# A change to a kernel

A Trainium2 kernel in raw Bass. Each change is traced through the code before it is run; then its result is given, and at the end why.

## The inputs

From the reference program:

~~~python
D_MODEL = 1024
BATCH = 1
SEQ = 1024
DEPTH = 2
N_META = 16
CONV_WIDTH = 4
NORM_EPS = 1e-6
RG_WIDTH = 2 * D_MODEL
RG_BLOCK = 256
RG_BLOCKS = RG_WIDTH // RG_BLOCK
RG_C = 8.0
DN_HEAD_DIM = 128
DN_QK_HEADS = D_MODEL // DN_HEAD_DIM
DN_V_HEADS = 2 * DN_QK_HEADS
DN_QK_WIDTH = DN_QK_HEADS * DN_HEAD_DIM
DN_V_WIDTH = DN_V_HEADS * DN_HEAD_DIM
DN_CONV_CH = 2 * DN_QK_WIDTH + DN_V_WIDTH
DN_PROJ = DN_CONV_CH + DN_V_WIDTH + 4 * DN_V_HEADS
CHUNK = 64
N_A_LAYERS = (DEPTH + 1) // 2
N_B_LAYERS = DEPTH // 2
kernel_name = "hybrid_rglru_gdn_meta_encoder"
_drawn_inputs = setup_inputs
def setup_inputs(seed: int = 0) -> dict:
    key = jax.random.key(seed)
    ks = jax.random.split(key, 16)
    nrm = jax.random.normal
    f32 = jnp.float32
    a0 = jax.random.uniform(ks[8], (N_A_LAYERS, 2, RG_WIDTH), f32, 0.9, 0.999)
    dt = jax.random.uniform(ks[13], (N_B_LAYERS, 2, DN_V_HEADS), f32, 0.001, 0.1)
    return {
        "x": nrm(ks[0], (BATCH, SEQ, D_MODEL), f32),
        "meta_tokens": nrm(ks[1], (N_META, D_MODEL), f32),
        "norm_w": 1.0 + 0.1 * nrm(ks[2], (DEPTH, 2, D_MODEL), f32),
        "rg_w_in": nrm(ks[3], (N_A_LAYERS, D_MODEL, 2 * RG_WIDTH), f32) * D_MODEL ** -0.5,
        "rg_conv_w": nrm(ks[4], (N_A_LAYERS, CONV_WIDTH, RG_WIDTH), f32) * CONV_WIDTH ** -0.5,
        "rg_conv_b": 0.01 * nrm(ks[5], (N_A_LAYERS, RG_WIDTH), f32),
        "rg_gate_w": nrm(ks[6], (N_A_LAYERS, 2, 2, RG_BLOCKS, RG_BLOCK, RG_BLOCK), f32) * RG_BLOCK ** -0.5,
        "rg_gate_b": 0.1 * nrm(ks[7], (N_A_LAYERS, 2, 2, RG_BLOCKS, RG_BLOCK), f32),
        "rg_lambda": jnp.log(a0) - jnp.log1p(-a0),
        "rg_w_out": nrm(ks[9], (N_A_LAYERS, RG_WIDTH, D_MODEL), f32) * RG_WIDTH ** -0.5,
        "dn_w_in": nrm(ks[10], (N_B_LAYERS, D_MODEL, DN_PROJ), f32) * D_MODEL ** -0.5,
        "dn_conv_w": nrm(ks[11], (N_B_LAYERS, CONV_WIDTH, DN_CONV_CH), f32) * CONV_WIDTH ** -0.5,
        "dn_a_log": jnp.log(jax.random.uniform(ks[12], (N_B_LAYERS, 2, DN_V_HEADS), f32, 1.0, 16.0)),
        "dn_dt_bias": jnp.log(jnp.expm1(dt)),
        "dn_norm_w": 1.0 + 0.1 * nrm(ks[14], (N_B_LAYERS, DN_HEAD_DIM), f32),
        "dn_w_out": nrm(ks[15], (N_B_LAYERS, DN_V_WIDTH, D_MODEL), f32) * DN_V_WIDTH ** -0.5,
    }
def setup_inputs(seed=0):
    import zlib
    import numpy as np
    out = dict(_drawn_inputs(seed))
    spreads = {}
    factors = {}
    for name, (base, spread) in spreads.items():
        noise = np.random.default_rng([zlib.crc32(name.encode()), seed]).standard_normal(out[name].shape)
        drawn = base * np.exp(spread * noise) if base else spread * noise
        out[name] = __import__('jax').numpy.asarray(drawn.astype(out[name].dtype))
    for name, factor in factors.items():
        out[name] = (out[name] * factor).astype(out[name].dtype)
    return out
~~~

## The kernel

This version passes the check below. Parts that the changes do not touch are left out, as marked.

~~~python
import math
from contextlib import ExitStack
import numpy as np
import concourse.bass as bass
from concourse import mybir
F32 = mybir.dt.float32
F32R = mybir.dt.float32r
ALU = mybir.AluOpType
ACT = mybir.ActivationFunctionType
P = 128
D = 1024
KT = D // P
SEQ, META = 1024, 16
T = SEQ + META
CH = 104
NC = T // CH
PIECES = [(0, 416), (416, 416), (832, 208)]
# ... lines 18 to 21 left out
QK_HEADS = 8
V_HEADS = 16
EPS = 1e-6
LEVELS = 7
# ... lines 26 to 29 left out
class Phase(ExitStack):
# ... lines 31 to 34 left out
    def semaphore(self, name):
        self.sems.append(self.enter_context(self.nc.semaphore(name)))
# ... lines 37 to 63 left out
    def __init__(self, sem, per=0, start=1):
        self.sem, self.per, self.start = sem, per, start
    def at(self, n, k):
        return n * self.per + (self.start + k)
# ... lines 68 to 76 left out
        ps = top.enter_context(nc.psum_tensor("ps", [P, 8, 512], F32))
        c = {
            "ident": sb(top, "ident", [P, P]),
            "ones": sb(top, "ones", [P, P]),
            "upto": sb(top, "upto", [CH, 2, CH]),
            "after": sb(top, "after", [CH, 2, CH]),
# ... lines 83 to 116 left out
def setup(nc, sb, ps, c, x, meta_tokens, norm_w, rg_conv_w, rg_conv_b, rg_gate_b, rg_lambda,
          dn_conv_w, dn_norm_w, h_dram):
    with Phase(nc) as s:
# ... lines 120 to 122 left out
        sem = lambda n: s.semaphore(n)
# ... lines 124 to 217 left out
        def _(e):
            for k in range(NC):
                e.wait_ge(row_t, k + 1)
                src = ps[:, 2 * (k % 2):2 * (k % 2) + 2, 0:4 * CH].rearrange("p a (b t) -> p a b t", t=CH)
                dst = ht[:, :, k * CH:(k + 1) * CH].rearrange("p (a b) t -> p a b t", b=4)
# ... lines 223 to 241 left out
        sem = lambda n: s.semaphore(n)
# ... lines 243 to 276 left out
def norms(nc, sb, ps, c, tag, h_dram, y_dram, post, pre, yhi, ylo, out=None):
    par = c["par"]
    with Phase(nc) as s:
        ht = sb(s, tag + "_h", [P, KT, T])
        yt = sb(s, tag + "_y", [P, KT, T]) if y_dram is not None else None
        sq = sb(s, tag + "_sq", [P, 2, T])
        rn = sb(s, tag + "_rn", [P, 2, T])
        tmp = sb(s, tag + "_tmp", [P, 2, T])
        orow = sb(s, tag + "_orow", [CH, 2, D])
        sem = lambda n: s.semaphore(tag + n)
        h_in = [sem(f"h_in{k}") for k in range(KT)]
        y_in = [sem(f"y_in{k}") for k in range(KT)]
        squared, summed, ln_done, rn_done = sem("squared"), sem("summed"), sem("ln"), sem("rn")
# ... lines 290 to 292 left out
        turned, row_done, out_done = sem("turned"), sem("row_done"), [sem("out0"), sem("out1")]
# ... lines 294 to 317 left out
        def _(e):
            for r, src in enumerate(rounds):
# ... lines 320 to 331 left out
                for i, (t0, tn) in enumerate(PIECES):
                    e.activation(rn[:, r, t0:t0 + tn], ps[:, 3 * r + i, 0:tn], ACT.Sqrt,
                                 scale=1.0 / D, bias=c["eps"][:, 0:1]).then_inc(ln_done, 1)
# ... lines 335 to 396 left out
class Weights:
# ... lines 398 to 406 left out
        self.split = s.counter(tag + "_w_split", per, 2)
# ... lines 408 to 410 left out
        for view, src in pairs:
            e.dma_start(view(self.raw[:, j % 2, :]), src).then_inc(self.loaded[j % 2].sem, 16)
    def split_unit(self, e, n, j, tile, used):
        slot = j % 2
        e.wait_ge(self.loaded[slot].sem, self.loaded[slot].at(n, 16 * sum(self.parts[slot:j + 1:2])))
        e.wait_ge(tile.sem, tile.at(n, used))
        hold(e, self.passed)
        e.tensor_copy(self.hi[:, slot, :], self.raw[:, slot, :]).then_inc(self.hi_done.sem, 1)
        e.wait_ge(self.hi_done.sem, self.hi_done.at(n, j + 1))
        e.tensor_tensor(self.lo[:, slot, :], self.raw[:, slot, :], self.hi[:, slot, :], ALU.subtract) \
            .then_inc(self.split.sem, 1)
def project(e, ps, bank, wt, blocks, moving, first=True, last=True):
    end = len(blocks) - 1
    for k, ((slot, col), (mhi, mlo)) in enumerate(zip(blocks, moving)):
        whi, wlo = wt.hi[:, slot, col:col + P], wt.lo[:, slot, col:col + P]
        for i, (t0, tn) in enumerate(PIECES):
            o = ps[:, bank + i, 0:tn]
            e.matmul(o, whi, mhi[:, t0:t0 + tn], start=(first and k == 0), stop=False)
            e.matmul(o, whi, mlo[:, t0:t0 + tn], start=False, stop=False)
            ins = e.matmul(o, wlo, mhi[:, t0:t0 + tn], start=False, stop=(last and k == end))
    return ins
def halves(ps, bank, row):
    yield ps[:, bank:bank + 2, 0:416], row[:, 0:832].rearrange("p (a t) -> p a t", a=2)
    yield ps[:, bank + 2, 0:208], row[:, 832:T]
def conv_taps(e, acc, xpad, weight, sem, n, base):
    for j in (1, 2, 3):
        e.scalar_tensor_tensor(acc, xpad[:, j:j + T], weight(j), acc, ALU.mult, ALU.add) \
            .then_inc(sem.sem, 1)
        e.wait_ge(sem.sem, sem.at(n, base + j))
def rg_loop(nc, sb, ps, c, yhi, ylo, w_in, gate_w, o_dram):
    with Phase(nc) as s:
        wt = Weights(nc, sb, s, "rg", (1, 1, 1, 1, 2, 2))
        xpad, xc = sb(s, "xpad", [P, 2, T + 4]), sb(s, "xc", [P, 2, T])
        xhi, xlo = sb(s, "xhi", [P, 2, T], F32R), sb(s, "xlo", [P, 2, T], F32R)
        zs = sb(s, "zs", [P, 2, T])
# ... lines 446 to 450 left out
        S = lambda name, per=0, start=1: s.counter("rg_" + name, per, start)
        tile = S("tile", 12, 5)
        apar_done, dpar_done, pad_done = S("apar", 5), S("dpar", 1), S("pad")
        x_out, tap0, taps = S("x_out", 4), S("tap0", 2), S("taps", 6)
        xhi_done, xlo_done = S("xhi", 2), S("xlo", 2)
        z_tanh, z_out = S("z_tanh", 4), S("z_out", 4)
# ... lines 457 to 465 left out
        def _(e):
# ... lines 467 to 473 left out
            def turn(n, first):
                for j, off in enumerate((0, P, W, W + P)):
                    wt.load(e, n, j, (lambda r: r.rearrange("p (k m) -> p k m", k=KT),
                                      cols[:, :, bass.ds(n * 256 + off, P)]))
                if not first:
                    store(n, 1)
                for d in range(2):
                    src = gate_w[0, d].rearrange("g n (t p) m -> p g (n t) m", p=P)
                    wt.load(e, n, 4 + d, *[
                        (lambda r, g=g: r.rearrange("p (g t m) -> p g t m", g=2, t=2)[:, g],
                         src[:, g, bass.ds(n * 2, 2), :]) for g in range(2)])
# ... lines 485 to 503 left out
        def _(e):
            rows = [(yhi[:, k, :], ylo[:, k, :]) for k in range(KT)]
            with e.Fori(0, RG_BLOCKS) as n:
                for j in range(4):
                    e.wait_ge(wt.split.sem, wt.split.at(n, j + 1))
                    if j < 2:
                        e.wait_ge(gate_out.sem, gate_out.at(n, 2 * j - 2))
                    else:
                        e.wait_ge(x_out.sem, x_out.at(n, 2 * j - 2))
# ... lines 513 to 515 left out
                conv = [(xhi[:, i, :], xlo[:, i, :]) for i in range(2)]
                for q in range(8):
                    d, g, t = q // 4, q // 2 % 2, q % 2
                    if q % 4 == 0:
                        e.wait_ge(wt.split.sem, wt.split.at(n, 5 + d))
                    if q < 2:
                        e.wait_ge(z_out.sem, z_out.at(n, 2 * q + 2))
                    else:
                        e.wait_ge(gate_out.sem, gate_out.at(n, 2 * q - 2))
                    project(e, ps, 3 * (q % 2), wt, [(d, g * 512 + i * 256 + t * P) for i in range(2)],
                            conv).then_inc(tile.sem, 1)
        @block.scalar
        def _(e):
# ... lines 529 to 531 left out
            with e.Fori(0, RG_BLOCKS) as n:
# ... lines 533 to 543 left out
                for t in range(2):
                    e.wait_ge(tile.sem, tile.at(n, t + 1))
                    e.wait_ge(taps.sem, taps.at(n, 0))
                    for src, dst in halves(ps, 3 * t, xpad[:, t, 1:T + 1]):
                        e.activation(dst, src, ACT.Copy).then_inc(x_out.sem, 1)
                    e.wait_ge(x_out.sem, x_out.at(n, 2 * t + 2))
# ... lines 550 to 553 left out
                for t in range(2):
                    e.wait_ge(tile.sem, tile.at(n, t + 3))
                    e.wait_ge(odone.sem, odone.at(n, 0))
                    for src, dst in halves(ps, 3 * t, zs[:, t, :]):
                        e.activation(dst, src, ACT.Tanh, scale=0.5).then_inc(z_tanh.sem, 1)
                    e.wait_ge(taps.sem, taps.at(n, 3 * t + 3))
                    e.activation(xhi[:, t, :], xc[:, t, :], ACT.Copy).then_inc(xhi_done.sem, 1)
# ... lines 561 to 589 left out
        def _(e):
            with e.Fori(0, RG_BLOCKS) as n:
# ... lines 592 to 598 left out
                for t in range(2):
                    e.wait_ge(z_tanh.sem, z_tanh.at(n, 2 * t + 2))
                    for src, dst in halves(ps, 3 * t, zs[:, t, :]):
                        e.scalar_tensor_tensor(dst, dst, 1.0, src, ALU.add, ALU.mult) \
                            .then_inc(z_out.sem, 1)
# ... lines 604 to 629 left out
def out_projection(nc, sb, ps, tag, w_out, o_dram, y_dram):
    with Phase(nc) as s:
        ohi, olo = sb(s, tag + "_ohi", [P, WT, T], F32R), sb(s, tag + "_olo", [P, WT, T], F32R)
        oraw = sb(s, tag + "_oraw", [P, 2, T])
        wt = Weights(nc, sb, s, tag, (1, 1, 1, 1))
        yo = sb(s, tag + "_yo", [P, 2, T])
        S = lambda name, per=0, start=1: s.counter(tag + "_" + name, per, start)
# ... lines 637 to 658 left out
        def _(e):
# ... lines 660 to 668 left out
            e.activation(ohi[:, WT - 1, :], oraw[:, 1, :], ACT.Copy).then_inc(hi_done.sem, 1)
            with e.Fori(0, KT // 2) as n:
                for t in range(2):
                    e.wait_ge(step.sem, step.at(n, 4))
                    e.wait_ge(stored[t].sem, stored[t].at(n, 0))
                    for src, dst in halves(ps, 3 * t, yo[:, t, :]):
                        e.activation(dst, src, ACT.Copy).then_inc(y_out.sem, 1)
# ... lines 676 to 687 left out
        def _(e):
            def turn(n, first):
                e.wait_ge(y_out.sem, y_out.at(n, 0))
                for j in range(4):
                    e.wait_ge(wt.split.sem, wt.split.at(n, j + 1))
                    for i in range(OPU):
                        k = OPU * j + i
                        if first:
                            e.wait_ge(lo_done.sem, lo_done.at(0, k + 1))
                        for t in range(2):
                            ins = project(e, ps, 3 * t, wt, [(j % 2, i * 2 * P + t * P)],
                                          [(ohi[:, k, :], olo[:, k, :])], k == 0, k == WT - 1)
                    ins.then_inc(step.sem, 1)
# ... lines 701 to 703 left out
def dn_tables(nc, sb, ps, c, t, yhi, ylo, w_in, a_log, dt_bias, rows_dram):
# ... lines 705 to 707 left out
    with Phase(nc) as s:
# ... lines 709 to 715 left out
        sem = lambda n: s.semaphore("ab_" + n)
        w_load, c_load, w_hi, w_lo, ab, act, dve = (sem(n) for n in
                                                   ("w_load", "c_load", "w_hi", "w_lo", "ab", "act", "dve"))
        sp, sums, tabs, row_t, row_out, stored, gdone = (sem(n) for n in
# ... lines 720 to 739 left out
        def _(e):
# ... lines 741 to 756 left out
            ins.then_inc(sums, 1)
# ... lines 758 to 768 left out
        def _(e):
            e.wait_ge(dve, 2)
            for k0, k1 in ((0, 8), (8, NC)):
                src = ps[0:CH, k0 // 8, 0:(k1 - k0) * AB].rearrange("p (k m) -> p k m", m=AB)
                e.activation(btok[:, k0:k1, :], src[:, :, HD:AB], ACT.Tanh, scale=0.5).then_inc(act, 1)
            e.activation(ex[:, :, :], xa[:, :, :], ACT.Abs).then_inc(act, 1)
            e.wait_ge(act, 3)
            e.activation(ex[:, :, :], ex[:, :, :], ACT.Exp, scale=-1.0).then_inc(act, 1)
# ... lines 777 to 779 left out
            e.wait_ge(sums, 1)
# ... lines 781 to 789 left out
            for i in range(2):
                e.wait_ge(row_t, i + 1)
                for b, (t0, tn) in enumerate(PIECES):
                    e.activation(rows[:, i, t0:t0 + tn], ps[0:HD, 5 + b, 0:tn], ACT.Copy).then_inc(row_out, 1)
# ... lines 794 to 820 left out
def dn_loop(nc, sb, ps, c, tabs, yhi, ylo, w_in, rows_dram, o_dram):
    PAIRS = NC // 2
    VO = 4 * P
    with Phase(nc) as s:
        wt = Weights(nc, sb, s, "dn", (1,) * 6)
        qk = sb(s, "qk", [P, 2, T])
        vo = sb(s, "vo", [P, 2, T])
        vrow, krow = sb(s, "vrow", [CH, NC, 2, P]), sb(s, "krow", [CH, NC, P])
        zs = sb(s, "dzs", [P, 2, T])
        m4 = 4 * CH
# ... lines 831 to 834 left out
        xx = wlo[:, 0:2 * m4].rearrange("p (b m i) -> p b m i", **shape)
        xt = wlo[:, 2 * m4:4 * m4].rearrange("p (b m i) -> p b m i", **shape)
# ... lines 837 to 848 left out
        sq, rn = part(P, 2, T), part(P, 2, T)
        used[0] = 0
        gm = part(CH, 2, 2, 2, CH)
        ee, lg, tb = (part(CH, 2, 4, CH) for _ in range(3))
        nh, qkt = part(CH, 4, 4, CH), part(CH, 4, 4, CH)
        qd, bring = part(P, 2, 4, CH), part(CH, 2, 4, CH)
        kt, st = part(CH, 2, 4, P), part(P, 2, 4, P)
        rr, vn = part(CH, 4, P), part(CH, 4, P)
        head = {k: sb(s, "head_" + k, [P if k == "gt" else CH, 2, NC, 2]) for k in ("g", "eg", "tail", "gt", "beta")}
        dpar = sb(s, "dn_dpar", [P, 4, 4])
        S = lambda name, per=0, start=1: s.counter("dn_" + name, per, start)
        tile = S("tile", 6, 2)
        pad_done, heads = S("pad", 1), S("heads", 5)
# ... lines 862 to 876 stand in the diff
        scaled, gated = S("scaled", 2), S("gated", 2)
        o_out = [S("o_out0", 16, 16), S("o_out1", 16, 16)]
        block = s.block()
        par = c["par"]
        chunk = lambda st_, d: (st_ if d == 0 else NC - 1 - st_)
# ... lines 882 to 885 left out
        dsts = (qk[:, 0, :], qk[:, 1, :], vo[:, 0, :], vo[:, 1, :])
        def nth(st_, i, k):
            return st_ // 2 * 2 * k + 2 * i + st_ % 2 + 1
        def schedule(e, n, pre, first, level, state):
            for p in range(-1, PAIRS + 1):
                for l in range(LEVELS + 1):
                    if 0 <= p < PAIRS:
# ... lines 893 to 903 left out
        def _(e):
            cols = w_in[0].rearrange("(k p) m -> p k m", p=P)
            rows = [rows_dram[i].rearrange("(d h) t -> d h t", d=2) for i in range(2)]
            def load(n, j):
                wt.load(e, n, j, (lambda r: r.rearrange("p (k m) -> p k m", k=KT),
                                  cols[:, :, bass.ds(n * MUL[j] + OFF[j], P)]))
            def rows_of(n, i, ring, sems, free, per, st_):
                b = st_ % 2
                if st_ < 2:
                    e.wait_ge(normed.sem, normed.at(n, 2))
                else:
                    e.wait_ge(free.sem, free.at(n, per * (st_ - 1)))
                hold(e, s.passed)
                for d in range(2):
                    src = rows[i][d][bass.ds(n * 2, 2), cs(st_, d)]
                    e.dma_start(ring[:, b, 2 * d:2 * d + 2, :],
                                src.partition_broadcast(P if i == 0 else CH)).then_inc(sems[b].sem, 16)
            def turn(n, last):
                for j in range(2, 6):
                    load(n, j)
# ... lines 924 to 934 stand in the diff
                    e.wait_ge(gated.sem, gated.at(n, r + 1))
                    hold(e, s.passed)
                    e.dma_start(o_dram.rearrange("a p t -> p a t")[:, bass.ds(n * 2 + r, 1), :],
                                vo[:, r:r + 1, :]).then_inc(o_out[r].sem, 16)
            load(0, 0), load(0, 1)
            with e.Fori(0, QK_HEADS - 1) as n:
                turn(n, False)
            turn(QK_HEADS - 1, True)
            for r in range(2):
                e.wait_ge(o_out[r].sem, o_out[r].at(QK_HEADS, 0))
        @block.gpsimd
# ... lines 946 to 957 stand in the diff
                hold(e, s.passed)
                e.memset(st[:, 0, :, :], 0.0).then_inc(s_init.sem, 1)
                eye = c["ident"][0:CH, 0:CH].unsqueeze(1).to_broadcast([CH, 4, CH])
                def pre(st_, l):
                    b, q4 = st_ % 2, st_ % 4
                    if l == 0:
                        if st_ >= 2:
                            e.wait_ge(dmat.sem, dmat.at(n, st_ - 1))
                        e.tensor_tensor(D4(lg[:, b, :, :]),
# ... lines 967 to 973 stand in the diff
                    e.tensor_tensor(nh[:, q4, :, :], nh[:, q4, :, :], bring[:, b, :, :], ALU.mult) \
                        .then_inc(nt_done.sem, 1)
                    e.wait_ge(nt_done.sem, nt_done.at(n, 2 * st_ + 1))
                    if st_ >= 4:
                        e.wait_ge(pm.sem, pm.at(n, nth(st_ - 4, 6, 8)))
                    e.tensor_tensor(nhr[:, q4, :, :], nh[:, q4, :, :], eye, ALU.add).then_inc(nt_done.sem, 1)
                    e.wait_ge(nt_done.sem, nt_done.at(n, 2 * st_ + 2))
                    if st_ >= 2:
                        e.wait_ge(xtm.sem, xtm.at(n, nth(st_ - 2, 0, 7)))
# ... lines 983 to 988 left out
                def state(st_, piece):
# ... lines 990 to 992 left out
                    e.wait_ge(c_in[b].sem, c_in[b].at(n, 32 * (st_ // 2 + 1)))
                    if st_ >= 2:
                        e.wait_ge(sm.sem, sm.at(n, st_ - 1))
                    for d in range(2):
                        ins = e.tensor_tensor(qd[:, b, 2 * d:2 * d + 2, :], qd[:, b, 2 * d:2 * d + 2, :],
                                              qk[:, 1, cs(st_, d)].unsqueeze(1).to_broadcast([P, 2, CH]),
                                              ALU.mult)
                    ins.then_inc(qd_done.sem, 1)
                    for d in range(2):
                        ins = e.tensor_tensor(kt[:, b, 2 * d:2 * d + 2, :],
                                              krow[:, chunk(st_, d), :].unsqueeze(1).to_broadcast([CH, 2, P]),
                                              head["tail"][:, d, st_, :].unsqueeze(2).to_broadcast([CH, 2, P]),
# ... lines 1005 to 1072 stand in the diff
                        e.wait_ge(xev.sem, xev.at(n, nth(st_, l - 2, 6)))
                    for m in range(4):
                        o = ps[0:CH, 2 * b, m * CH:(m + 1) * CH]
                        if l < LEVELS:
                            rhs = ident_r[:, 0, :] if l == 0 else xx[:, b, m, :]
                            ins = e.matmul(o, nhr[:, q4, m, :], rhs, start=True, stop=True)
                        else:
                            e.matmul(o, nh[:, q4, m, :], xx[:, b, m, :].bitcast(F32), start=True, stop=False)
                            ins = e.matmul(o, ident_r[:, 1, :], xx[:, b, m, :], start=False, stop=True)
                    ins.then_inc(pm.sem, 1)
                def level(st_, l):
# ... lines 1084 to 1086 left out
                    xt_ = (xt1 if l == 1 else xt)[:, b]
                    e.wait_ge(pev.sem, pev.at(n, nth(st_, l, 8)))
                    if l == 1:
                        e.wait_ge(x1t_done.sem, x1t_done.at(n, st_ + 1))
# ... lines 1091 to 1097 stand in the diff
                                           pp[:, b, m, :], start=True, stop=True)
                        ins.then_inc(xm.sem, 1)
                    for m in range(4):
                        o = ps[0:CH, 2 * b + 1, m * CH:(m + 1) * CH]
                        if l == LEVELS:
                            e.matmul(o, ident_r[:, 0, :], xt_[:, m, :], start=True, stop=False)
                        ins = e.matmul(o, pp[:, b, m, :], xt_[:, m, :], start=(l < LEVELS), stop=True)
                    ins.then_inc(xtm.sem, 1)
                def state(st_, piece):
                    b, q4 = st_ % 2, st_ % 4
                    if piece == 0:
                        if st_ == 0:
                            e.wait_ge(s_init.sem, s_init.at(n, 1))
                            e.wait_ge(row_done.sem, row_done.at(n, 8))
                        else:
                            e.wait_ge(snew.sem, snew.at(n, st_))
# ... lines 1114 to 1118 left out
                    elif piece == 1:
                        e.wait_ge(r_done.sem, r_done.at(n, st_ + 1))
                        e.wait_ge(tb_done.sem, tb_done.at(n, st_ + 1))
                        for m in range(4):
                            ins = e.matmul(ps[0:CH, 7, m * P:(m + 1) * P], tb[:, b, m, :], rr[:, m, :],
                                           start=True, stop=True)
                        ins.then_inc(vm.sem, 1)
                    else:
# ... lines 1127 to 1134 left out
                        for m in range(4):
                            o = ps[:, 6, m * CH:(m + 1) * CH]
                            e.matmul(o, st[:, b, m, :], qd[:, b, m, :], start=True, stop=False)
# ... lines 1138 to 1150 stand in the diff
                e.wait_ge(pad_done.sem, pad_done.at(n, 1))
                def copy_in(j):
                    e.wait_ge(tile.sem, tile.at(n, j + 1))
                    if j >= 2:
                        e.wait_ge(taps.sem, taps.at(n, 3 * (j - 1)))
                    for src, dst in halves(ps, 3 * (j % 2), xpad[:, j % 2, 1:T + 1]):
                        e.activation(dst, src, ACT.Copy).then_inc(x_out.sem, 1)
                    e.wait_ge(x_out.sem, x_out.at(n, 2 * j + 2))
                    e.wait_ge(heads.sem, heads.at(n, 5))
                    if j >= 2:
                        e.wait_ge(o_out[j - 2].sem, o_out[j - 2].at(n, 0))
                    e.activation(dsts[j], xpad[:, j % 2, 0:T], ACT.Copy, scale=dpar[:, 0, j:j + 1]) \
                        .then_inc(tap0.sem, 1)
                def tanh(j):
                    e.wait_ge(taps.sem, taps.at(n, 3 * j + 3))
                    if j >= 2:
                        e.wait_ge(silu.sem, silu.at(n, j - 1))
# ... lines 1168 to 1174 stand in the diff
                    if g < 5:
                        dst = vrow[:, 2 * g:2 * g + 2, :, :].rearrange("p a b m -> p (a b m)")
                        e.activation(dst, ps[0:CH, 6 + g % 2, :], ACT.Copy, scale=0.5) \
                            .then_inc(row_done.sem, 1)
                    else:
                        k0, k1 = 4 * (g - 5), min(4 * (g - 4), NC)
# ... lines 1181 to 1221 stand in the diff
                        e.activation(vn[:, :, :], ps[0:CH, 7, :], ACT.Copy).then_inc(vn_done.sem, 1)
                schedule(e, n, pre, lambda *_: None, level, state)
                e.wait_ge(oacc.sem, oacc.at(n, 2 * NC))
                e.wait_ge(snew.sem, snew.at(n, NC))
# ... lines 1226 to 1232 stand in the diff
        @block.vector
        def _(e):
            with e.Fori(0, QK_HEADS) as n:
# ... lines 1236 to 1247 left out
                def conv(j):
                    e.wait_ge(tap0.sem, tap0.at(n, j + 1))
                    conv_taps(e, dsts[j], xpad[:, j % 2, :], lambda i: dpar[:, i, j:j + 1], taps, n, 3 * j)
                def silu_of(j):
                    e.wait_ge(th_done.sem, th_done.at(n, j + 1))
                    e.scalar_tensor_tensor(dsts[j], tht[:, j % 2, :], 1.0, dsts[j], ALU.add, ALU.mult) \
# ... lines 1254 to 1274 stand in the diff
                            e.wait_ge(pm.sem, pm.at(n, nth(st_ - 4, 7, 8)))
                        e.tensor_tensor(D4(nh[:, st_ % 4, :, :]),
                                        gm[:, b, :, 0, :].unsqueeze(2).to_broadcast([CH, 2, 2, CH]),
                                        D4(ee[:, b, :, :]), ALU.mult).then_inc(nb_done.sem, 1)
                    elif l == 6:
                        if st_ >= 4:
                            e.wait_ge(om.sem, om.at(n, st_ - 3))
# ... lines 1282 to 1287 stand in the diff
                    if l == 0 and st_ >= 2:
                        e.wait_ge(tb_done.sem, tb_done.at(n, st_ - 1))
                    P4 = ps[0:CH, 2 * b, 0:m4].rearrange("p (m i) -> p m i", m=4)
                    if l == LEVELS:
                        e.tensor_tensor(pp[:, b, :, :], P4,
                                        c["ident"][0:CH, 0:CH].unsqueeze(1).to_broadcast([CH, 4, CH]),
                                        ALU.add).then_inc(pev.sem, 1)
                        return
                    dst = (xx if l == 0 else pp)[:, b, :, :]
                    e.tensor_tensor(D4(dst), D4(P4),
                                    c["level_mask"][:, l, :, 0:CH].unsqueeze(2).to_broadcast([CH, 2, 2, CH]),
# ... lines 1299 to 1307 stand in the diff
                    if st_ >= 2:
                        e.wait_ge(vm.sem, vm.at(n, st_ - 1))
                    e.tensor_tensor(D4(tb[:, b, :, :]),
                                    D4(ps[0:CH, 2 * b + 1, 0:m4].rearrange("p (m i) -> p m i", m=4)),
                                    head["beta"][:, :, st_, :].unsqueeze(3).to_broadcast([CH, 2, 2, CH]),
                                    ALU.mult).then_inc(tb_done.sem, 1)
                def state(st_, piece):
                    b = st_ % 2
                    if piece == 0:
# ... lines 1317 to 1319 left out
                        else:
                            e.wait_ge(row_done.sem, row_done.at(n, 8))
# ... lines 1322 to 1327 left out
                    elif piece == 2:
# ... lines 1329 to 1331 left out
                        else:
                            e.wait_ge(snew.sem, snew.at(n, st_))
# ... lines 1334 to 1338 left out
                        ins.then_inc(snew.sem, 1)
                        e.wait_ge(om.sem, om.at(n, st_ + 1))
                        if st_ >= 5:
                            e.wait_ge(oacc.sem, oacc.at(n, 2 * st_))
                        for d in range(2):
                            src = ps[:, 6, d * 2 * CH:(d + 1) * 2 * CH].rearrange("p (r i) -> p r i", r=2)
                            dst = vo[:, :, cs(st_, d)]
                            if st_ < PAIRS:
                                e.tensor_copy(dst, src).then_inc(oacc.sem, 1)
                            else:
                                e.tensor_tensor(dst, dst, src, ALU.add).then_inc(oacc.sem, 1)
                schedule(e, n, pre, first, level, state)
                for i in range(2):
                    e.wait_ge(rn_done.sem, rn_done.at(n, i + 3))
# ... lines 1353 to 1355 left out
                    e.tensor_tensor(vo[:, i, :], vo[:, i, :], zs[:, i, :], ALU.mult).then_inc(gated.sem, 1)
# ... lines 1357 to 1372 left out
~~~

## The check

Each version is built for the chip and then run in the instruction-level simulator with its race detector on. The run must end, and the outputs must be finite and agree with the reference within bounds. A version can fail by a data race, a semaphore race, a deadlock, NaN or inf, wrong values, a read of memory that it has not written, or a refusal by the build. The simulator fills memory that was never written with NaN and refuses most reads of bytes that still belong to an earlier tile.

## Change 1, to the kernel above

~~~diff
--- before.py
+++ after.py
@@ -862,15 +862,14 @@
         ident_r, eye_done = sb(s, "ident_r", [CH, 2, CH], F32R), S("eye")
         x_out, tap0, taps, th_done, silu = S("x_out", 8), S("tap0", 4), S("taps", 12), S("th", 4), S("silu", 4)
         z_tanh, z_out = S("z_tanh", 4), S("z_out", 4)
-        sq_done, ssum, ln_done, rn_done, normed = S("sq", 4), S("ssum", 4), S("ln", 8), S("rn", 4), S("normed", 2)
+        sq_done, ssum, ln_done, rn_done, normed = S("sq", 4), S("ssum", 4), S("ln", 8, 3), S("rn", 4), S("normed", 2)
         turned, row_done = S("turned", 8), S("row_done", 8)
         b_in, c_in = [S(f"b_in{i}", 32 * PAIRS, 16) for i in (0, 1)], [S(f"c_in{i}", 32 * PAIRS, 16) for i in (0, 1)]
         lg_done, gram, dmat, gm_done, e_done = S("lg", NC), S("gram", NC), S("dmat", NC), S("gm", NC), S("e", NC)
         nb_done, nt_done, x1t_done, qkt_done = S("nb", NC), S("nt", 2 * NC), S("x1t", NC), S("qkt", NC)
         pm, pev = S("pm", (LEVELS + 1) * NC), S("pev", (LEVELS + 1) * NC)
         xm, xev = S("xm", 6 * NC), S("xev", 6 * NC)
-        xtm, tb_done = S("xtm", 7 * NC), S("tb", NC)
-        xtev = [S(f"xtev{b}", 6 * PAIRS) for b in (0, 1)]
+        xtm, xtev, tb_done = S("xtm", 7 * NC), S("xtev", 6 * NC), S("tb", NC)
         qd_done, kt_done, s_init = S("qd", NC), S("kt", NC), S("s_init", 1)
         ksm, r_done, vm, vn_done = S("ksm", NC), S("r", NC), S("vm", NC), S("vn", NC)
         om, sm, oacc, snew = S("om", NC), S("sm", NC), S("oacc", 2 * NC), S("snew", NC)
@@ -924,11 +923,11 @@
                 for st_ in (0, 1):
                     rows_of(n, 1, bring, b_in, nt_done, 2, st_)
                 for p in range(PAIRS):
-                    for st_ in (2 * p, 2 * p + 1):
-                        rows_of(n, 0, qd, c_in, om, 1, st_)
                     if p + 1 < PAIRS:
                         for st_ in (2 * p + 2, 2 * p + 3):
                             rows_of(n, 1, bring, b_in, nt_done, 2, st_)
+                    for st_ in (2 * p, 2 * p + 1):
+                        rows_of(n, 0, qd, c_in, om, 1, st_)
                 if not last:
                     load(n + 1, 0), load(n + 1, 1)
                 for r in range(2):
@@ -946,12 +945,14 @@
         def _(e):
             e.tensor_copy(ident_r[:, 0, :], c["ident"][0:CH, 0:CH])
             e.tensor_scalar(ident_r[:, 1, :], c["ident"][0:CH, 0:CH], -1.0, None, ALU.mult).then_inc(eye_done.sem, 1)
-            with e.Fori(0, QK_HEADS) as n:
+            def split(n, j):
+                wt.split_unit(e, n, j, tile, j - 1)
+            def turn(n, last):
                 e.wait_ge(gated.sem, gated.at(n, 0))
                 hold(e, s.passed)
                 e.memset(xpad[:, :, 0:1], 0.0)
                 e.memset(xpad[:, :, T + 1:T + 4], 0.0).then_inc(pad_done.sem, 1)
-                for j in range(6):
+                for j in range(2, 6):
                     wt.split_unit(e, n, j, tile, j - 1)
                 e.wait_ge(normed.sem, normed.at(n, 2))
                 e.wait_ge(heads.sem, heads.at(n, 5))
@@ -967,7 +968,7 @@
                                         c["after"][:, :, :].unsqueeze(2).to_broadcast([CH, 2, 2, CH]),
                                         head["g"][:, :, st_, :].unsqueeze(3).to_broadcast([CH, 2, 2, CH]),
                                         ALU.mult).then_inc(lg_done.sem, 1)
-                    if l != 5:
+                    if l != 2 + 2 * b:
                         return
                     e.wait_ge(nb_done.sem, nb_done.at(n, st_ + 1))
                     e.wait_ge(b_in[b].sem, b_in[b].at(n, 32 * (st_ // 2 + 1)))
@@ -1005,68 +1006,87 @@
                                               ALU.mult)
                     ins.then_inc(kt_done.sem, 1)
                 schedule(e, n, pre, lambda *_: None, lambda *_: None, state)
+                if not last:
+                    e.wait_ge(tb_done.sem, tb_done.at(n, NC))
+                    split(n + 1, 0), split(n + 1, 1)
+            split(0, 0), split(0, 1)
+            with e.Fori(0, QK_HEADS - 1) as n:
+                turn(n, False)
+            turn(QK_HEADS - 1, True)
         @block.tensor
         def _(e):
             moving = [(yhi[:, k, :], ylo[:, k, :]) for k in range(KT)]
             e.wait_ge(eye_done.sem, eye_done.at(0, 1))
             with e.Fori(0, QK_HEADS) as n:
-                for j in range(6):
+                def unit(j, bank):
                     e.wait_ge(wt.split.sem, wt.split.at(n, j + 1))
-                    if j < 2:
-                        e.wait_ge(ln_done.sem, ln_done.at(n, 0))
-                    elif j < 6:
-                        e.wait_ge(x_out.sem, x_out.at(n, 2 * j - 2))
-                    project(e, ps, 3 * (j % 2), wt, [(j % 2, k * P) for k in range(KT)], moving) \
+                    project(e, ps, bank, wt, [(j % 2, k * P) for k in range(KT)], moving) \
                         .then_inc(tile.sem, 1)
-                for g in range(5):
-                    if g == 0:
-                        e.wait_ge(silu.sem, silu.at(n, 4))
-                        e.wait_ge(snew.sem, snew.at(n, 0))
-                    elif g >= 2:
+                def sums(i, bank, square):
+                    e.wait_ge(sq_done.sem, sq_done.at(n, square + 1))
+                    for b, (t0, tn) in enumerate(PIECES):
+                        ins = e.matmul(ps[:, bank + b, 0:tn], c["ones"][:, :], sq[:, i, t0:t0 + tn],
+                                       start=True, stop=True)
+                    ins.then_inc(ssum.sem, 1)
+                def by_tokens(g):
+                    if g >= 2:
                         e.wait_ge(row_done.sem, row_done.at(n, g - 1))
                     for i in range(4):
-                        k = 2 * g + i // 2
-                        ins = e.transpose(ps[0:CH, 6 + g % 2, i * P:(i + 1) * P],
-                                          vo[:, i % 2, k * CH:(k + 1) * CH], c["ident"][:, :])
+                        k = 2 * g + i // 2 if g < 5 else 4 * (g - 5) + i
+                        if k < NC:
+                            src = vo[:, i % 2, k * CH:(k + 1) * CH] if g < 5 else qk[:, 0, k * CH:(k + 1) * CH]
+                            ins = e.transpose(ps[0:CH, 6 + g % 2, i * P:(i + 1) * P], src, c["ident"][:, :])
                     ins.then_inc(turned.sem, 1)
-                for i in range(2):
-                    e.wait_ge(sq_done.sem, sq_done.at(n, i + 1))
-                    e.wait_ge(z_out.sem, z_out.at(n, 2 * i + 2))
-                    for b, (t0, tn) in enumerate(PIECES):
-                        ins = e.matmul(ps[:, 3 * i + b, 0:tn], c["ones"][:, :], sq[:, i, t0:t0 + tn],
-                                       start=True, stop=True)
-                    ins.then_inc(ssum.sem, 1)
+                e.wait_ge(ln_done.sem, ln_done.at(n, -2))
+                unit(0, 0)
+                e.wait_ge(ln_done.sem, ln_done.at(n, 0))
+                unit(1, 3)
+                for j in (2, 3):
+                    e.wait_ge(x_out.sem, x_out.at(n, 2 * j - 2))
+                    unit(j, 3 * (j % 2))
+                e.wait_ge(x_out.sem, x_out.at(n, 6))
+                sums(0, 0, 0)
+                e.wait_ge(x_out.sem, x_out.at(n, 8))
+                unit(4, 3)
+                e.wait_ge(ln_done.sem, ln_done.at(n, 2))
+                sums(1, 0, 1)
+                e.wait_ge(silu.sem, silu.at(n, 4))
+                e.wait_ge(snew.sem, snew.at(n, 0))
+                for g in range(5):
+                    by_tokens(g)
+                e.wait_ge(normed.sem, normed.at(n, 1))
                 for g in range(5, 8):
-                    e.wait_ge(normed.sem, normed.at(n, 1))
-                    e.wait_ge(row_done.sem, row_done.at(n, g - 1))
-                    for k in range(4 * (g - 5), min(4 * (g - 4), NC)):
-                        ins = e.transpose(ps[0:CH, 6 + g % 2, (k % 4) * P:(k % 4 + 1) * P],
-                                          qk[:, 0, k * CH:(k + 1) * CH], c["ident"][:, :])
-                    ins.then_inc(turned.sem, 1)
+                    by_tokens(g)
                 def pre(st_, l):
                     b = st_ % 2
-                    if l == 1:
+                    if l == 0:
                         if st_ < 2:
                             e.wait_ge(normed.sem, normed.at(n, 2))
+                            e.wait_ge(z_out.sem, z_out.at(n, 2))
                         else:
                             e.wait_ge(e_done.sem, e_done.at(n, st_ - 1))
                         for d in range(2):
                             ins = e.matmul(ps[0:CH, 4 + b, d * 2 * CH:(d + 1) * 2 * CH], qk[:, 0, cs(st_, d)],
                                            qk[:, :, cs(st_, d)], start=True, stop=True)
                         ins.then_inc(gram.sem, 1)
-                    elif l == 3:
+                    elif l == 1:
                         e.wait_ge(lg_done.sem, lg_done.at(n, st_ + 1))
                         e.wait_ge(gm_done.sem, gm_done.at(n, st_ + 1))
                         for m in range(4):
                             ins = e.matmul(ps[0:CH, 4 + b, m * CH:(m + 1) * CH], lg[:, b, m, :],
                                            c["upto"][:, m // 2, :], start=True, stop=True)
                         ins.then_inc(dmat.sem, 1)
+                        if st_ == 1:
+                            e.wait_ge(ln_done.sem, ln_done.at(n, 4))
+                            unit(5, 0)
                 def first(st_, l):
                     b, q4 = st_ % 2, st_ % 4
                     if l == 0:
                         e.wait_ge(nt_done.sem, nt_done.at(n, 2 * st_ + 2))
                         if st_ >= 2:
                             e.wait_ge(pev.sem, pev.at(n, nth(st_ - 2, 7, 8)))
+                        else:
+                            e.wait_ge(z_out.sem, z_out.at(n, 4))
                     elif l == 1:
                         e.wait_ge(pev.sem, pev.at(n, nth(st_, 0, 8)))
                     else:
@@ -1091,7 +1111,7 @@
                         if st_ >= 2:
                             e.wait_ge(tb_done.sem, tb_done.at(n, st_ - 1))
                     else:
-                        e.wait_ge(xtev[b].sem, xtev[b].at(n, 6 * (st_ // 2) + l - 1))
+                        e.wait_ge(xtev.sem, xtev.at(n, nth(st_, l - 2, 6)))
                     if l < LEVELS:
                         for m in range(4):
                             ins = e.matmul(ps[0:CH, 2 * b, m * CH:(m + 1) * CH], xt_[:, m, :],
@@ -1138,13 +1158,8 @@
                             ins = e.matmul(o, vn[:, m, :], qkt[:, q4, m, :], start=False, stop=True)
                         ins.then_inc(om.sem, 1)
                 schedule(e, n, pre, first, level, state)
-                for i in range(2):
-                    e.wait_ge(sq_done.sem, sq_done.at(n, i + 3))
-                    e.wait_ge(tb_done.sem, tb_done.at(n, NC))
-                    for b, (t0, tn) in enumerate(PIECES):
-                        ins = e.matmul(ps[:, 3 * i + b, 0:tn], c["ones"][:, :], sq[:, i, t0:t0 + tn],
-                                       start=True, stop=True)
-                    ins.then_inc(ssum.sem, 1)
+                e.wait_ge(tb_done.sem, tb_done.at(n, NC))
+                sums(0, 0, 2), sums(1, 3, 3)
         @block.scalar
         def _(e):
             with e.Fori(0, QK_HEADS) as n:
@@ -1168,7 +1183,7 @@
                     e.activation(tht[:, j % 2, :], dsts[j], ACT.Tanh, scale=0.5).then_inc(th_done.sem, 1)
                 def z(i):
                     e.wait_ge(tile.sem, tile.at(n, i + 5))
-                    for src, dst in halves(ps, 3 * i, zs[:, i, :]):
+                    for src, dst in halves(ps, 3 - 3 * i, zs[:, i, :]):
                         e.activation(dst, src, ACT.Tanh, scale=0.5).then_inc(z_tanh.sem, 1)
                 def turn_out(g):
                     e.wait_ge(turned.sem, turned.at(n, g + 1))
@@ -1181,41 +1196,42 @@
                         dst = krow[:, k0:k1, :].rearrange("p a m -> p (a m)")
                         e.activation(dst, ps[0:CH, 6 + g % 2, 0:(k1 - k0) * P], ACT.Copy) \
                             .then_inc(row_done.sem, 1)
-                def inverse_norm(i, base, **kw):
+                def log_sums(i, bank, base, **kw):
                     e.wait_ge(ssum.sem, ssum.at(n, base + i + 1))
-                    for src, dst in halves(ps, 3 * i, rn[:, i, :]):
+                    for src, dst in halves(ps, bank, rn[:, i, :]):
                         e.activation(dst, src, ACT.Ln, bias=c["eps"][:, 0:1], **kw).then_inc(ln_done.sem, 1)
-                copy_in(0), copy_in(1), tanh(0), copy_in(2), tanh(1), copy_in(3), tanh(2), z(0), tanh(3), z(1)
-                for i in range(2):
+                def square(i):
                     e.wait_ge(silu.sem, silu.at(n, i + 1))
                     e.activation(sq[:, i, :], qk[:, i, :], ACT.Square, scale=0.5).then_inc(sq_done.sem, 1)
-                for g in range(5):
-                    turn_out(g)
-                for i in range(2):
-                    inverse_norm(i, 0)
-                e.wait_ge(ln_done.sem, ln_done.at(n, 4))
-                for i in range(2):
+                def inverse_norm(i):
+                    log_sums(i, 0, 0)
+                    e.wait_ge(ln_done.sem, ln_done.at(n, 2 * i + 2))
                     e.activation(rn[:, i, :], rn[:, i, :], ACT.Exp, scale=-0.5,
                                  bias=c["q_bias" if i else "k_bias"][:, 0:1]).then_inc(rn_done.sem, 1)
-                for g in range(5, 8):
+                copy_in(0), copy_in(1), tanh(0), copy_in(2), tanh(1), square(0), copy_in(3), square(1)
+                tanh(2), tanh(3), inverse_norm(0), z(0), inverse_norm(1)
+                for g in range(8):
                     turn_out(g)
                 def pre(st_, l):
                     b = st_ % 2
-                    if l == 3:
+                    if l == 1:
                         e.wait_ge(dmat.sem, dmat.at(n, st_ + 1))
                         if st_ >= 2:
                             e.wait_ge(qkt_done.sem, qkt_done.at(n, st_ - 1))
                         e.activation(ee[:, b, :, :], ps[0:CH, 4 + b, 0:m4], ACT.Exp).then_inc(e_done.sem, 1)
+                        if st_ == 1:
+                            z(1)
                 def level(st_, l):
-                    b = st_ % 2
-                    if not 1 <= l < LEVELS:
+                    if not 1 <= l < LEVELS or st_ % 2 == 0:
                         return
-                    e.wait_ge(xm.sem, xm.at(n, nth(st_, l - 1, 6)))
-                    e.activation(xx[:, b, :, :], ps[0:CH, 2 * b, 0:m4], ACT.Copy).then_inc(xev.sem, 1)
-                    if b == 0:
+                    for st_ in (st_ - 1, st_):
+                        e.wait_ge(xm.sem, xm.at(n, nth(st_, l - 1, 6)))
+                        e.activation(xx[:, st_ % 2, :, :], ps[0:CH, 2 * (st_ % 2), 0:m4], ACT.Copy) \
+                            .then_inc(xev.sem, 1)
+                    for st_ in (st_ - 1, st_):
                         e.wait_ge(xtm.sem, xtm.at(n, nth(st_, l - 1, 7)))
-                        e.activation(xt[:, b, :, :], ps[0:CH, 2 * b + 1, 0:m4], ACT.Copy) \
-                            .then_inc(xtev[0].sem, 1)
+                        e.activation(xt[:, st_ % 2, :, :], ps[0:CH, 2 * (st_ % 2) + 1, 0:m4], ACT.Copy) \
+                            .then_inc(xtev.sem, 1)
                 def state(st_, piece):
                     if piece == 1:
                         e.wait_ge(vm.sem, vm.at(n, st_ + 1))
@@ -1226,7 +1242,7 @@
                 for i in range(2):
                     e.activation(sq[:, i, :], vo[:, i, :], ACT.Square).then_inc(sq_done.sem, 1)
                 for i in range(2):
-                    inverse_norm(i, 2, scale=1.0 / P)
+                    log_sums(i, 3 * i, 2, scale=1.0 / P)
                 e.wait_ge(ln_done.sem, ln_done.at(n, 8))
                 for i in range(2):
                     e.activation(rn[:, i, :], rn[:, i, :], ACT.Exp, scale=-0.5).then_inc(rn_done.sem, 1)
@@ -1254,21 +1270,23 @@
                         .then_inc(silu.sem, 1)
                 def z(i):
                     e.wait_ge(z_tanh.sem, z_tanh.at(n, 2 * i + 2))
-                    for src, dst in halves(ps, 3 * i, zs[:, i, :]):
+                    for src, dst in halves(ps, 3 - 3 * i, zs[:, i, :]):
                         e.scalar_tensor_tensor(dst, dst, 1.0, src, ALU.add, ALU.mult).then_inc(z_out.sem, 1)
-                conv(0), conv(1), silu_of(0), conv(2), silu_of(1), conv(3), silu_of(2), z(0), silu_of(3), z(1)
+                conv(0), conv(1), silu_of(0), conv(2), silu_of(1), conv(3), silu_of(2), silu_of(3)
                 for i in range(2):
                     e.wait_ge(rn_done.sem, rn_done.at(n, i + 1))
                     e.tensor_tensor(qk[:, i, :], qk[:, i, :], rn[:, i, :], ALU.mult).then_inc(normed.sem, 1)
+                    if i == 0:
+                        z(0)
                 e.wait_ge(normed.sem, normed.at(n, 2))
                 def pre(st_, l):
                     b = st_ % 2
-                    if l == 1:
+                    if l == 0:
                         e.wait_ge(gram.sem, gram.at(n, st_ + 1))
                         e.tensor_tensor(gm[:, b].rearrange("p d k i -> p (d k i)"), ps[0:CH, 4 + b, 0:m4],
                                         c["gram_mask"][:, :, :, :].rearrange("p d k i -> p (d k i)"), ALU.mult) \
                             .then_inc(gm_done.sem, 1)
-                    elif l == 4:
+                    elif l == 2:
                         e.wait_ge(e_done.sem, e_done.at(n, st_ + 1))
                         e.wait_ge(gm_done.sem, gm_done.at(n, st_ + 1))
                         if st_ >= 4:
@@ -1282,6 +1300,8 @@
                         e.tensor_tensor(D4(qkt[:, st_ % 4, :, :]),
                                         gm[:, b, :, 1, :].unsqueeze(2).to_broadcast([CH, 2, 2, CH]),
                                         D4(ee[:, b, :, :]), ALU.mult).then_inc(qkt_done.sem, 1)
+                        if st_ == 1:
+                            z(1)
                 def first(st_, l):
                     b = st_ % 2
                     e.wait_ge(pm.sem, pm.at(n, nth(st_, l, 8)))
@@ -1299,9 +1319,6 @@
                                     ALU.mult).then_inc(pev.sem, 1)
                 def level(st_, l):
                     b = st_ % 2
-                    if b == 1 and 1 <= l < LEVELS:
-                        e.wait_ge(xtm.sem, xtm.at(n, nth(st_, l - 1, 7)))
-                        e.tensor_copy(xt[:, b, :, :], ps[0:CH, 2 * b + 1, 0:m4]).then_inc(xtev[1].sem, 1)
                     if l < LEVELS:
                         return
                     e.wait_ge(xtm.sem, xtm.at(n, nth(st_, 6, 7)))
~~~

### Trace

1. The hunks in order.
   - `ln_done` gets start 3; the two `xtev` counters become one with per `6*NC`.
   - DMA queue: `bring` loads move before `qd` loads.
   - GpSimd: splits 0 and 1 move to the end of the previous turn, after `tb_done`; the `nt` step moves from l=5 to `2 + 2*b`.
   - TensorE: units become `unit(j, bank)`, with unit 4 in banks 3-5 and unit 5 in banks 0-2, issued inside `pre(1, 1)`. Both q/k sums use banks 0-2. Gram and dmat move to l=0 and 1.
   - ScalarE: squares and norms move earlier, `z(i)` reads bank `3 - 3*i`, and `level` handles a pair at its odd member.
   - VectorE: `z(0)` follows normed 1, `z(1)` sits in `pre` at st_=1, and the odd `xt` copy is gone.

2. Counters. `at(n, k)` is `n*per + start + k`, so `ln_done.at(0, -2)` = 1 and `at(0, 0)` = 3 are met at the start. At n=1, `at(1, -2)` = 9 = 3+6: four logs of the q/k norms plus two from `log_sums(0, 0, 2)`. Banks 0-2 are then read, and `unit(0, 0)` may write. Unit 1 waits 11, all eight, so banks 3-5 are read. A turn makes 2+2+2+2 = 8 increments, matching per 8.

3. Early splits. `split(n + 1, 0)` waits `tile.at(n + 1, -1)` = 6n+7, start 2 plus 6n+5: unit 4 is done. `split(n + 1, 1)` waits 6n+8: unit 5 is done. `xx` and `xt` share `wt.lo`. Could a split overwrite them in use? `tb_done.at(n, NC)` follows `xtm` index 6 of the last step, and TensorE matmuls complete in program order, so every `xx`, `xt` and `nhr` read is past. DMA loads 0 and 1 of the next turn stand before the `gated` wait, so there is no cycle there.

4. TensorE front part, turn 0. Units 0 and 1 go to banks 0 and 3; units 2 and 3 wait x_out 2 and 4. `sums(0, 0, 0)` waits x_out 6, so unit 2 has been read out of banks 0-2. Unit 4 waits x_out 8, so unit 3 is out of banks 3-5. `sums(1, 0, 1)` waits ln 2. Does ScalarE reach all this? Its order is copy 0, copy 1, tanh 0, copy 2, tanh 1, square 0, copy 3, square 1. `square(0)` needs silu 1, which VectorE issues after `conv(1)`; `square(1)` needs silu 2, after `conv(2)`, fed by copy 2. Copy 3 needs tile 4, issued before the sums. `inverse_norm(0)`, `z(0)` (tile 5) and `inverse_norm(1)` follow in the order TensorE supplies them. VectorE does normed 1, z(0), normed 2. No cycle.

5. Squares earlier: `sq` and `rn` are overlaid by later `part` tiles. Might `sq` alias `xpad`, still used by `conv(3)`? Its allocation lines are left out. The printed wait of `qd` and `bring` on `normed` fits a layout in which `rn` covers them: sizes 2088 and 2080 for `xpad` and `tht`, then `sq` 4168-6248, `rn` 6248-8328, against `qd` and `bring` at 6656-8320. This is inference, yet no printed line shows an alias.

6. Bank moves at the schedule's start. Gram writes banks 4 and 5; unit 4 sits in 3-5. `z_out.at(n, 2)` at st_<2 means `z(0)` has read both halves. Unit 5 enters banks 0-2 after `ln_done.at(n, 4)`, when the q norm's logs are read. First products use banks 0 and 2, and levels use 1 and 3; `z_out.at(n, 4)` in `first` covers unit 5. The Trainium skill makes any two engines in one bank and quadrant an error; every pair here is ordered.

7. Is z_out 4 reachable before `first(0, 0)`? Unit 5 follows dmat of step 1, ScalarE's `z(1)` follows its Exp, and VectorE's `z(1)` follows qkt of step 1 at l=6. The schedule's first trip is p=-1 while levels need p>=0, so these precede on each queue. Unit 5's own split is on GpSimd before its schedule. No cycle.

8. Unit 5 now reads `hi` and `lo` slot 1 while pre-steps run. Who writes there? `xx` by VectorE and `xt` by ScalarE come only after `first` has passed z_out 4, closed. GpSimd writes `nhr` and `xt1` at steps 0 and 1 with no printed wait on tile 6. If `nhr` takes `wt.hi` columns 0-1664, slots q4=0,1 end at 832, inside weight slot 0 (1024), whose last reader, unit 4, precedes `normed`. Slot q4=2 follows `nb_done` of step 2, which VectorE issues after `z(1)`. That layout closes. If `xt1` lay in `wt.hi` above 1024 it would race; the lines that place it are left out. This stays the open risk.

9. Pair evacuation. ScalarE at odd st_ waits xm of both, writes both `xx`, then both `xt`. TensorE issues both members of a level before needing either result: `xev` index l-2 was made at level l-1. The `xtev` wait `nth(st_, l - 2, 6)` at l=2, steps 0 and 1, is 1 and 2; at l=7, step 9: 4*12+10+2 = 60 = 6*NC. Overwriting `xt` waits on `xtm`, after its last reader; overwriting `xx` waits on `xm`, after pm on the same queue. Closed.

10. DMA order and the earlier `nt`. GpSimd in trip p needs `bring` for pair p+1. The queue gives it after `qd` of pair p-1, which waits `om` of pair p-2, finished in trip p-1. `qd` of pair p waits `om` of pair p-1, issued in trip p; GpSimd uses it one trip later. GpSimd's wait on xtm index 0 of `st_ - 2` at l=2 or 4 follows TensorE's level 1. The old order with the earlier `nt` would be tighter; the new one fits.

11. Turn end. `sums(0, 0, 2)` and `sums(1, 3, 3)` wait `sq_done` 3 and 4 and `tb_done`. ScalarE's squares follow its last Exp of banks 4 and 5, and `tb_done` follows the last read of bank 3, so banks 3-5 are free. ssum totals four, sq four, rn four. `by_tokens` covers k 0-9 in both halves, with `normed` 1 before `qk` is transposed.

12. Weighing: every changed bank and counter closes on printed lines. The riskiest new access is unit 5's late read of weight slot 1 beside GpSimd's pre-writes; for `nhr` in the likely layout, slot arithmetic and VectorE's `z(1)` before `nb_done` of step 2 close it, while `xt1` rests on unseen placement. The forecast is a pass, with a data race as the main alternative.

Verdict before the run: it passes the check (chance of passing: 75 in 100).

### Result

The version passed the check.

## Why change 1 passed

A near version deadlocked:

~~~text
DeadlockException: Deadlock detected!
simulate(): machine quiescent with 23 timeline(s) still parked — deadlock:
  Core 0: SP waits for PE, PE waits for PL, PL waits for SP.
  The program has branches, so an instruction said to be still to come may never run.
  Core 0: SP is stuck at I-3725 (EventSemaphore, just before kernel.py:918): dn_om (Sem131) is 2 and must be >= 3. PE I-5648 (Matmult, kernel.py:1158) adds 1 on each pass of its loop, and PE is stuck in that loop at I-5775; 9 more instructions would add to it.
[cut]
~~~

From that version to this one:

~~~diff
--- before.py
+++ after.py
@@ -924,9 +924,9 @@
                     rows_of(n, 1, bring, b_in, nt_done, 2, st_)
                 for p in range(PAIRS):
-                    for st_ in (2 * p, 2 * p + 1):
-                        rows_of(n, 0, qd, c_in, om, 1, st_)
                     if p + 1 < PAIRS:
                         for st_ in (2 * p + 2, 2 * p + 3):
                             rows_of(n, 1, bring, b_in, nt_done, 2, st_)
+                    for st_ in (2 * p, 2 * p + 1):
+                        rows_of(n, 0, qd, c_in, om, 1, st_)
                 if not last:
                     load(n + 1, 0), load(n + 1, 1)
~~~

The rule comes from the code: a DMA queue issues in order, so a `bring` load behind a blocked `qd` load cannot start.

The change moves GpSimd's use of `bring` from `l != 5` to `l != 2 + 2 * b`, earlier in a trip of the schedule. The line that keeps it right is the reordered `rows_of(n, 1, bring, b_in, nt_done, 2, st_)`, now ahead of the pair's `qd` loads.

The near version differs only there. Its message says `dn_om` is 2 and must be >= 3. `om` starts at 1, and the wait is `free.at(n, per * (st_ - 1))`. On the first head 3 means `st_` = 3, so the stuck load is `qd` of step 3. Behind it in the old order stand the `bring` loads of steps 4 and 5. PE has made `om` for step 0 only, and waits for PL. PL waits for SP, likely at the `b_in` wait of step 4 or 5, while PE likely lacks a GpSimd product that the second `om` needs; the message is cut before those pairs.

In the new order these `bring` loads themselves wait on `nt_done`, and the `qd` loads ahead of them are only those of steps 0 and 1, which wait on `normed` and not on `om`. The original kernel had the same old order, but used `bring` only at `l` = 5; the placement of `state` is left out.

On a chip. No chip run of this version is shown, and a pass in the simulator leaves that open.

The trace in hindsight. The forecast was right. Step 10 decided it: `bring` for pair p+1 stands behind `qd` of pair p-1, which waits for `om` of pair p-2.

Step 10 is false in "would be tighter": that combination deadlocks, at `qd` of step 3. Step 6 is false in "levels use 1 and 3": levels below `LEVELS` also write banks 0 and 2, through `2 * b`; `z_out` covers those too.

Step 12 ranked unit 5's late read as the riskiest access, not the DMA order.

Step 5 and the `nhr` and `xt1` placement in step 8 rested on guessed layout. Steps 7, 9 and 10 rested on the left-out body of `schedule`. The pass settles the `xt1` doubt for the simulator.

To carry over. When a consumer of a DMA-loaded ring is moved earlier in a software pipeline, check which loads stand ahead of it on the same in-order queue, and whether their waits need work that comes after the consumer's new place.
